# A change to a kernel

A Trainium2 kernel in Tile for eight cores. Each change is traced through the code before it is run; then its result is given, and at the end why.

## The inputs

From the reference program:

~~~python
D_MODEL = 2048
BATCH = 1
SEQ = 512
DEPTH = 1
PLE_DIM = 256
RMS_EPS = 1e-6
N_HEADS = 16
QK_NOPE_DIM = 128
QK_ROPE_DIM = 64
V_HEAD_DIM = 128
QK_HEAD_DIM = QK_NOPE_DIM + QK_ROPE_DIM
Q_LORA_RANK = 768
KV_LORA_RANK = 512
ROPE_THETA = 10000.0
Q_BLOCK = 128
D_RNN = D_MODEL
RNN_BLOCKS = 16
RNN_BLOCK_DIM = D_RNN // RNN_BLOCKS
CONV_WIDTH = 4
LRU_C = 8.0
PEER_HEADS = 8
N_KEYS = 128
N_EXPERTS = N_KEYS * N_KEYS
PEER_QUERY_DIM = 256
PEER_HALF = PEER_QUERY_DIM // 2
PEER_TOPK = 16
PEER_CHUNK = 128
IN_SPLITS = (Q_LORA_RANK, KV_LORA_RANK, QK_ROPE_DIM, D_RNN, D_RNN, D_MODEL, D_MODEL)
IN_WIDTH = Q_LORA_RANK + KV_LORA_RANK + QK_ROPE_DIM + 2 * D_RNN + 2 * D_MODEL
kernel_name = 'hybrid_mla_rglru_peer_block'
~~~

## The kernel

This version passes the check below. Parts that the changes do not touch are left out, as marked.

~~~python
import numpy as np
import ml_dtypes
from contextlib import ExitStack
from concourse import bass, mybir
from concourse.kernels.custom_comms.mesh import (
    tile_mesh_allgather_device,
    tile_mesh_alltoall_device,
)
from concourse.libnrt import PhysicalAddress, get_dma_mask_from_physical, logical_to_physical_core_id
AX = ("core_a", "core_b", "hbm")
def input_shard_spec():
    return {
        "w_uq": (None, None, AX),
        "w_ukv": (None, None, AX),
        "q_norm": (None, AX),
        "kv_norm": (None, AX),
        "w_attn_o": (None, None, AX),
        "conv_w": (None, None, AX),
        "conv_b": (None, AX),
        "w_rg_a": (None, AX, None, None),
        "b_rg_a": (None, AX, None),
        "w_rg_x": (None, AX, None, None),
# ... lines 23 to 31 left out
def _tables():
    f32, f16, b16 = np.float32, np.float16, ml_dtypes.bfloat16
    p = np.arange(128)
    half = 32
    inv = 1.0 / (10000.0 ** (np.arange(half, dtype=f32) / half))
    ang = inv[p % half][:, None].astype(f32) * np.arange(512, dtype=f32)[None, :]
    cos = np.cos(ang).astype(f32)
    sin = np.sin(ang).astype(f32)
# ... lines 40 to 47 left out
    c16 = np.concatenate([np.eye(128, dtype=f32), pd, pr, np.full((128, 128), 1 / 16.0, f32), np.tile(p.astype(f32), (128, 1))], 1).astype(f16)
# ... lines 49 to 52 left out
    c32 = np.concatenate([blk, np.tile(np.arange(16, dtype=f32), (128, 1))], 1).astype(f32)
    io = (np.arange(8)[:, None, None] * 16 + np.arange(16)[None, None, :] + np.zeros((1, 128, 1))).astype(f32)
    return cs, c16, cb, c32, io
def kernel(tc, ins, outs):
    nc = tc.nc
    B16, F16, F32, U32 = mybir.dt.bfloat16, mybir.dt.float16, mybir.dt.float32, mybir.dt.uint32
    ALU = mybir.AluOpType
    ACT = mybir.ActivationFunctionType
    AXL = mybir.AxisListType
    G = [list(range(8))]
    out = outs[0]
    ds = bass.ds
    V, S, P_, T = nc.vector, nc.scalar, nc.gpsimd, nc.tensor
# ... lines 66 to 78 left out
    def bank(shape=None, dt=F32, name="b"):
        return ps.tile(shape or [128, 512], dt, tag="b", name=name)
    cnt = [0]
    def evac(o, i, scale=None):
        cnt[0] += 1
        if cnt[0] % 2:
            if scale is None:
                V.tensor_copy(o, i)
            else:
                V.tensor_scalar(out=o, in0=i, scalar1=scale, scalar2=None, op0=ALU.mult)
        else:
            if scale is None:
                S.copy(o, i)
            else:
                S.activation(o, i, ACT.Copy, scale=scale)
    SP, PE = mybir.EngineType.SP, mybir.EngineType.PE
    ms = ExitStack()
    ms.enter_context(tc.manual_schedule(engines={SP, PE}))
    c16 = con.tile([128, 640], F16, name="c16")
    cb = con.tile([128, 512], B16, name="cb")
    gn = con.tile([16, 128], B16, name="gn")
    sync.dma_start(out=cb[:, 0:128], in_=d_cb[:, 0:128])
    sync.dma_start(out=gn[:], in_=ins["attn_norm"][0].rearrange("(k p) -> k p", p=128))
    wrm = con.tile([128, 512], B16, name="wrm")
# ... lines 103 to 107 left out
    for t in range(4):
        x_ = big.tile([128, 2048], B16, tag=f"s{12 + t}", name=f"x{t}")
# ... lines 110 to 113 left out
    pid = nc.sync.partition_id()
    c32 = con.tile([128, 144], F32, name="c32")
    io = con.tile([128, 16], F32, name="io")
    gl = con.tile([8, 3, 256], B16, name="gl")
    S.preload_act_table_set("exp_and_others")
    id16, pd16, pr16, inv32, iota128 = (c16[:, i * 128:(i + 1) * 128] for i in range(5))
    idb, maskb, oneb, selb = (cb[:, i * 128:(i + 1) * 128] for i in range(4))
    blk, iota16 = c32[:, 0:128], c32[:, 128:144]
    hown = con.tile([128, 4, 256], F32, name="hown")
    xp = con.tile([128, 16, 64], F16, name="xp")
    prjT = con.tile([128, 16, 64], F16, name="prjT")
    one1p = con.tile([128, 1], F32, name="one1p")
    P_.memset(one1p[:], 1.0)
    mhalf = con.tile([128, 4], F32, name="mhalf")
    P_.memset(mhalf[:], -0.5)
    def rsqrt_small(dst, src, n):
        S.activation(dst, src, ACT.Ln)
        S.activation(dst, dst, ACT.Exp, scale=-0.5)
# ... lines 132 to 139 left out
    gb3 = con.tile([128, 3, 256], B16, name="gb3")
    def gains():
        for i in range(3):
            pb = bank([128, 256])
            T.matmul(pb[:], lhsT=selb[0:8, :], rhs=gl[:, i, :], start=True, stop=True)
            S.copy(gb3[:, i, :], pb[:])
    def own_stats(pool, ts, pin=lambda i: i):
        n = len(ts)
        ss = pool.tile([128, 4], F32, name="ssn", bufs=2)
        for t in ts:
            jk = pool.tile([128, 256], F16, name="jk", bufs=2)
            pin(S.activation(jk[:], hown[:, t, :], ACT.Square, accum_out=ss[:, t - ts[0]:t - ts[0] + 1]))
        pb = bank([128, 4])
        T.matmul(pb[:, 0:n], lhsT=blk, rhs=ss[:, 0:n], start=True, stop=True)
        rs = pool.tile([128, 4], F32, name="rsn", bufs=2)
        pin(V.tensor_scalar(out=rs[:, 0:n], in0=pb[:, 0:n], scalar1=1e-6, scalar2=None, op0=ALU.add))
        P_.tensor_tensor(out=rs[:, 0:n], in0=rs[:, 0:n], in1=mhalf[:, 0:n], op=ALU.pow)
        return rs
    def own_scale(pool, ts, rs, gi, dt=F16, name="xn", pin=lambda i: i):
        xn = pool.tile([128, len(ts), 256], dt, name=name, tag=f"{name}{len(ts)}")
        for i, t in enumerate(ts):
            pin(V.scalar_tensor_tensor(out=xn[:, i, :], in0=hown[:, t, :], scalar=rs[:, i:i + 1], in1=gb3[:, gi, :], op0=ALU.mult, op1=ALU.mult))
        return xn
    def own_T(xn, ts, dst, pin=lambda i: i):
        n = len(ts)
        pt = bank([128, 2, n, 128], F16)
        for h in range(2):
            for i in range(n):
                T.transpose(pt[:, h, i, :], xn[:, i, h * 128:(h + 1) * 128], id16)
        dv = dst.rearrange("p (b h) j -> p h b j", h=2)
        for h in range(2):
            pin((S.copy if h else V.tensor_copy)(dv[:, h, :, ts[0] * 16:(ts[0] + n) * 16].rearrange("p b j -> p j b"), pt[:, h].rearrange("p t (a b) -> p (t a) b", b=8)))
    def nat(ap):
        return ap.rearrange("p (r t a) -> p t r a", r=8, t=4)
    def nat_out(ap):
        return ap.rearrange("p (t r a) -> p t r a", r=8, t=4)
    uT = []
    uS = []
    def u_load(n):
        for e in range(len(uS), len(uS) + n):
            us = big.tile([128, 2048], B16, tag=f"s{e}", name=f"ut{e}")
            sync.dma_start(out=us[:], in_=ins["peer_u"][0, e * 128:(e + 1) * 128, :])
            uS.append(us)
    def u_tiles(n, pin=lambda i: i, act=False):
        for e in range(len(uT), len(uT) + n):
            us = uS[e]
            for h in range(2):
                pt = bank([128, 8, 128], B16)
                for k in range(8):
                    T.transpose(pt[:, k, :], us[:, (h * 8 + k) * 128:(h * 8 + k + 1) * 128], idb)
                pin((S.copy if h or act else V.tensor_copy)(us[:, h * 1024:(h + 1) * 1024], pt[:].rearrange("p k f -> p (k f)")))
            uT.append(us[:].rearrange("p (k f) -> p k f", k=16))
    win = ins["w_in"]
    wc = Bp.tile([128, 16, 224], B16, name="wc")
# ... lines 194 to 196 left out
    gqb = Bp.tile([96, 1], B16, name="gqb")
    sync.dma_start(out=gqb[:], in_=ins["q_norm"][0, :].rearrange("(p o) -> p o", o=1))
    gkb = Bp.tile([64, 1], B16, name="gkb")
    sync.dma_start(out=gkb[:], in_=ins["kv_norm"][0, :].rearrange("(p o) -> p o", o=1))
    wis = {}
    def win_load(gi, off):
        wi = Ap.tile([128, 16, 256], B16, name="wi", bufs=2)
        sync.dma_start(out=wi[:], in_=win[0, :, ds(pid * 256 + off, 256)].rearrange("(k p) f -> p k f", p=128))
        wis[gi] = wi
    win_load(0, 1344)
    nT = Ap.tile([128, 16, 512], F16, name="nT")
    gT = Up.tile([128, 16], F32, name="gT")
    kp = tc.keep_in_program_order
    sas = []
    dgs = []
    def x_square(t):
        sa = Up.tile([128, 1], F32, name="sa", bufs=4)
        sb_ = Up.tile([128, 1], F32, name="sb_", bufs=4)
        j1 = big.tile([128, 2048], B16, tag="s10", name="j1")
        j2 = big.tile([128, 2048], B16, tag="s11", name="j2")
        kp(S.activation(j1[:, 0:1536], xs[t][:, 0:1536], ACT.Square, accum_out=sa[:]))
        kp(V.scalar_tensor_tensor(out=j2[:, 0:512], in0=xs[t][:, 1536:2048], scalar=1.0, in1=xs[t][:, 1536:2048], op0=ALU.mult, op1=ALU.mult, accum_out=sb_[:]))
        sas.append((sa, sb_))
    def x_rms(t):
        sa, sb_ = sas[t]
        kp(V.tensor_tensor(out=sa[:], in0=sa[:], in1=sb_[:], op=ALU.add))
        kp(V.tensor_scalar(out=sa[:], in0=sa[:], scalar1=1.0 / 2048, scalar2=1e-6, op0=ALU.mult, op1=ALU.add))
        P_.tensor_tensor(out=sa[:], in0=sa[:], in1=mhalf[:, 0:1], op=ALU.pow)
    def x_diag(t):
        dg = Up.tile([128, 128], F16, name="dg", bufs=4)
        kp(V.tensor_scalar(out=dg[:], in0=id16, scalar1=sas[t][0][:], scalar2=None, op0=ALU.mult))
        dgs.append(dg)
    def x_T(t, kqs):
        for kq in kqs:
            pb = bank([128, 4, 128])
            for k in range(4):
                T.matmul(pb[:, k, :], lhsT=xs[t][:, (kq * 4 + k) * 128:(kq * 4 + k + 1) * 128], rhs=dgs[t][:], start=True, stop=True)
            if kq == 1 or (t, kq) == (3, 3):
                for k in range(4):
                    kp(S.activation(nT[:, kq * 4 + k, t * 128:(t + 1) * 128], pb[:, k, :], ACT.Copy, scale=gT[:, kq * 4 + k:kq * 4 + k + 1]))
            else:
                eng = V
                kp(eng.tensor_tensor(out=nT[:, kq * 4:kq * 4 + 4, t * 128:(t + 1) * 128], in0=pb[:],
                                   in1=gT[:, kq * 4:kq * 4 + 4].unsqueeze(2).to_broadcast([128, 4, 128]), op=ALU.mult))
# ... lines 241 to 243 left out
    pk = bank()
    def s1(pb, c0, c1, half):
        hs = slice(half * 256, half * 256 + 256)
        for k in range(16):
            T.matmul(pb[:, hs], lhsT=wc[:, k, c0:c1], rhs=nT[:, k, hs], start=(k == 0), stop=(k == 15))
# ... lines 249 to 271 left out
    cwb = Up.tile([128, 2, 4], B16, name="cwb")
    for j in range(4):
        sync.dma_start(out=cwb[:, :, j], in_=ins["conv_w"][0, j, :].rearrange("(m p) -> p m", p=128))
    vb = Up.tile([128, 8], B16, name="vb")
# ... lines 276 to 279 left out
    wra = Up.tile([128, 2, 128], B16, name="wra")
    sync.dma_start(out=wra[:], in_=ins["w_rg_a"][0].rearrange("m p f -> p m f"))
    wrx = Up.tile([128, 2, 128], B16, name="wrx")
    sync.dma_start(out=wrx[:], in_=ins["w_rg_x"][0].rearrange("m p f -> p m f"))
    cw = Up.tile([128, 2, 4], F32, name="cw")
    V.tensor_copy(cw[:], cwb[:])
    vf = Up.tile([128, 8], F32, name="vf")
    V.tensor_copy(vf[:], vb[:])
    hb = Up.tile([128, 4], F32, name="hb")
    V.tensor_scalar(out=hb[:], in0=vf[:, 2:6], scalar1=0.5, scalar2=None, op0=ALU.mult)
    lam = vf[:, 6:8]
    ab = Up.tile([128, 2], F32, name="ab")
    S.activation(ab[:], lam, ACT.Abs)
    S.activation(ab[:], ab[:], ACT.Exp, scale=-1.0)
    lp = Up.tile([128, 2], F32, name="lp")
    V.tensor_scalar(out=lp[:], in0=ab[:], scalar1=1.0, scalar2=None, op0=ALU.add)
    S.activation(lp[:], lp[:], ACT.Ln)
    rl = Up.tile([128, 2], F32, name="rl")
    V.tensor_scalar(out=rl[:], in0=lam, scalar1=-1.0, scalar2=0.0, op0=ALU.mult, op1=ALU.max)
    sp4 = Up.tile([128, 2], F32, name="sp4")
    V.tensor_tensor(out=sp4[:], in0=rl[:], in1=lp[:], op=ALU.add)
    nsp4 = Up.tile([128, 2], F32, name="nsp4")
    V.tensor_scalar(out=nsp4[:], in0=sp4[:], scalar1=-4.0, scalar2=None, op0=ALU.mult)
    V.tensor_scalar(out=sp4[:], in0=sp4[:], scalar1=4.0, scalar2=None, op0=ALU.mult)
# ... lines 304 to 309 left out
    cst = Bp.tile([128, 1024], F16, name="cst")
    sync.dma_start(out=cst[:], in_=d_cs[:, :])
    cosT, sinT = cst[:, 0:512], cst[:, 512:1024]
    gq = Bp.tile([96, 1], F32, name="gq")
    V.tensor_copy(gq[:], gqb[:])
    gk = Bp.tile([64, 1], F32, name="gk")
    V.tensor_copy(gk[:], gkb[:])
    payq = Bp.tile([96, 512], F16, name="payq")
    payk = Bp.tile([64, 512], F16, name="payk")
    pays = Bp.tile([16, 1024], F16, name="pays")
    glq = Bp.tile([128, 6, 512], F16, name="glq")
    glk = Bp.tile([128, 4, 512], F16, name="glk")
    gls = Bp.tile([128, 1024], F16, name="gls")
    V.tensor_scalar(out=payq[:], in0=pq[:], scalar1=gq[:], scalar2=None, op0=ALU.mult)
    tile_mesh_allgather_device(tc, glq[:], payq[:], "R (i j) f -> S (R i) j f", sizes={"j": 6}, replica_groups=G)
    sqq = Bp.tile([96, 512], B16, name="sqq")
    S.activation(sqq[:], pq[:], ACT.Square)
    sqk = Bp.tile([64, 512], B16, name="sqk")
    S.activation(sqk[:], pk[0:64, :], ACT.Square)
    V.tensor_scalar(out=payk[:], in0=pk[0:64, :], scalar1=gk[:], scalar2=None, op0=ALU.mult)
    tile_mesh_allgather_device(tc, glk[:], payk[:], "R (i j) f -> S (R i) j f", sizes={"j": 4}, replica_groups=G)
    krs = Bp.tile([128, 512], F16, name="krs")
    S.copy(krs[64:128, :], pk[64:128, :])
    wuq = Bp.tile([128, 6, 640], B16, name="wuq")
    sync.dma_start(out=wuq[:, :, 0:384], in_=ins["w_uq"][0].rearrange("(p r) f -> p r f", r=6))
    wukv = Bp.tile([128, 4, 512], B16, name="wukv")
    sync.dma_start(out=wukv[:], in_=ins["w_ukv"][0].rearrange("(p r) f -> p r f", r=4))
    for d_, s_, w_ in ((384, 160, 32), (416, 128, 32), (448, 352, 32), (480, 320, 32), (512, 128, 64), (576, 320, 64)):
        P_.tensor_copy(wuq[:, :, d_:d_ + w_], wuq[:, :, s_:s_ + w_])
    bgb = Up.tile([128, 4], B16, name="bgb")
    bgt = ins["b_gate"][0].rearrange("(g c p) -> c p g", g=2, p=128)
    sync.dma_start(out=bgb[:, 0:2], in_=ins["b_gate"][0, ds(pid * 256, 256)].rearrange("(m p) -> p m", p=128))
    sync.dma_start(out=bgb[:, 2:4], in_=ins["b_gate"][0, ds(pid * 256 + 2048, 256)].rearrange("(m p) -> p m", p=128))
    bgh = Up.tile([128, 4], F32, name="bgh")
    V.tensor_scalar(out=bgh[:], in0=bgb[:], scalar1=0.5, scalar2=None, op0=ALU.mult)
    xr = Cp.tile([128, 2, 516], F16, name="xr")
    V.memset(xr[:, :, 0:4], 0.0)
    gy = Cp.tile([128, 2, 512], F16, name="gy")
    tha = Cp.tile([128, 2, 512], F16, name="tha")
    thr = Cp.tile([128, 2, 512], F16, name="thr")
    def win_chain(gi, m, half, st):
        if half == 0:
            st[gi, m] = bank()
        pb = st[gi, m]
        for k in range(half * 8, half * 8 + 8):
            T.matmul(pb[:], lhsT=wis[gi][:, k, m * 128:(m + 1) * 128], rhs=nT[:, k, :], start=(k == 0), stop=(k == 15))
        if half == 0:
            return
        if gi == 0:
            V.tensor_copy(xr[:, m, 4:516], pb[:])
        elif gi == 1:
            kp(S.activation(gy[:, m, :], pb[:], ACT.Gelu_apprx_tanh))
        else:
            dst = tha if gi == 2 else thr
            S.activation(dst[:, m, :], pb[:], ACT.Tanh, bias=bgh[:, (gi - 2) * 2 + m:(gi - 2) * 2 + m + 1], scale=0.5)
    wst = {}
    win_load(2, 5440)
    win_load(3, 7488)
    xo = Up.tile([128, 4, 256], B16, name="xo")
    for t in range(4):
        sync.dma_start(out=xo[:, t, :], in_=ins["x"][0, ds(pid * 16 + t * 128, 16), :].rearrange("a (b c) -> (a b) c", c=256))
    P_.tensor_copy(hown[:], xo[:])
    sync.dma_start(out=io[:], in_=d_io[ds(pid, 1), :, :].rearrange("o p f -> (o p) f"))
    u_load(4)
    wpq = Qp.tile([128, 16, 256], B16, name="wpq", tag="wq")
    sync.dma_start(out=wpq[:], in_=ins["w_peer_q"][0].rearrange("(k p) f -> p k f", p=128))
    win_chain(0, 0, 0, wst)
    psq = bank([16, 512])
    T.matmul(psq[:], lhsT=oneb[0:96, 0:16], rhs=sqq[:], start=True, stop=True)
    V.tensor_scalar(out=pays[:, 0:512], in0=psq[:], scalar1=1.0 / 768, scalar2=None, op0=ALU.mult)
    psk = bank([16, 512])
    T.matmul(psk[:], lhsT=oneb[0:64, 0:16], rhs=sqk[:], start=True, stop=True)
    V.tensor_scalar(out=pays[:, 512:1024], in0=psk[:], scalar1=1.0 / 512, scalar2=None, op0=ALU.mult)
    tile_mesh_allgather_device(tc, gls[:], pays[:], "R k f -> S (R k) f", replica_groups=G)
    win_chain(0, 0, 1, wst)
    for gi, m in ((0, 1), (1, 0)):
        for half in range(2):
            win_chain(gi, m, half, wst)
    prq = bank()
    prk = bank()
    T.matmul(prq[:], lhsT=inv32, rhs=gls[:, 0:512], start=True, stop=True)
    T.matmul(prk[:], lhsT=inv32, rhs=gls[:, 512:1024], start=True, stop=True)
    rq = Bp.tile([128, 512], F32, name="rq")
    rk = Bp.tile([128, 512], F32, name="rk")
    V.tensor_scalar(out=rq[:], in0=prq[:], scalar1=1e-6, scalar2=None, op0=ALU.add)
    V.tensor_scalar(out=rk[:], in0=prk[:], scalar1=1e-6, scalar2=None, op0=ALU.add)
    kp(S.preload_act_table_set("natural_log_exp_and_others"))
    kp(S.activation(rq[:], rq[:], ACT.Ln))
    kp(S.activation(rk[:], rk[:], ACT.Ln))
    kp(S.activation(rq[:], rq[:], ACT.Exp, scale=-0.5))
    kp(S.activation(rk[:], rk[:], ACT.Exp, scale=-0.5))
    for half in range(2):
        win_chain(1, 1, half, wst)
    ypay = Up.tile([128, 2, 512], F16, name="ypay")
    tiny = con.tile([128, 1], F32, name="tiny")
    V.memset(tiny[:], 1e-18)
    rt = {}
    for m in range(2):
        xc, xc16, th, ti, tt_, dn = (big.tile([128, 2048] if n_ == "xc16" else [128, 1024], F16 if n_ == "xc16" else F32, tag=f"s{4 + m * 6 + i_}", name=f"{n_}{m}")[:, 0:512] for i_, n_ in enumerate(("xc", "xc16", "th", "ti", "tt", "dn")))
        aa = th
        rt[m] = (xc, ti, aa, tt_, dn)
        V.tensor_scalar(out=xc[:], in0=xr[:, m, 4:516], scalar1=cw[:, m, 3:4], scalar2=vf[:, m:m + 1], op0=ALU.mult, op1=ALU.add)
        for j in (2, 1, 0):
            V.scalar_tensor_tensor(out=xc[:], in0=xr[:, m, 1 + j:513 + j], scalar=cw[:, m, j:j + 1], in1=xc[:], op0=ALU.mult, op1=ALU.add)
        V.tensor_copy(xc16[:], xc[:])
        pa = bank()
        T.matmul(pa[:], lhsT=wra[:, m, :], rhs=xc16[:], start=True, stop=True)
        tc.keep_in_program_order(S.activation(th[:], pa[:], ACT.Tanh, bias=hb[:, m:m + 1], scale=0.5))
        px = bank()
        T.matmul(px[:], lhsT=wrx[:, m, :], rhs=xc16[:], start=True, stop=True)
        tc.keep_in_program_order(S.activation(ti[:], px[:], ACT.Tanh, bias=hb[:, 2 + m:3 + m], scale=0.5))
        tc.keep_in_program_order(S.activation(tt_[:], th[:], ACT.Tanh, bias=sp4[:, m:m + 1], scale=sp4[:, m:m + 1]))
# ... lines 422 to 427 left out
    def rg_tail(m):
        xc, ti, aa, tt_, dn = rt[m]
        V.tensor_tensor(out=tt_[:], in0=tt_[:], in1=dn[:], op=ALU.subtract)
        S.activation(tt_[:], tt_[:], ACT.Exp, scale=0.5)
        V.memset(tt_[:, 0:1], 1.0)
        V.scalar_tensor_tensor(out=ti[:], in0=ti[:], scalar=1.0, in1=xc[:], op0=ALU.add, op1=ALU.mult)
        V.scalar_tensor_tensor(out=tt_[:], in0=tt_[:], scalar=0.5, in1=ti[:], op0=ALU.mult, op1=ALU.mult)
        V.tensor_tensor_scan(out=dn[:], data0=aa[:], data1=tt_[:], initial=0.0, op0=ALU.mult, op1=ALU.add)
        V.tensor_tensor(out=ypay[:, m, :], in0=dn[:], in1=gy[:, m, :], op=ALU.mult)
    kp(S.preload_act_table_set("exp_and_others"))
    qn = Cp.tile([128, 2, 512], F16, name="qn")
    qcols = (0, 192)
    for h in range(2):
        pb = bank()
        for r in range(6):
            T.matmul(pb[:], lhsT=wuq[:, r, qcols[h]:qcols[h] + 128], rhs=glq[:, r, :], start=(r == 0), stop=(r == 5))
        V.tensor_tensor(out=qn[:, h, :], in0=pb[:], in1=rq[:], op=ALU.mult)
# ... lines 445 to 450 left out
    t1 = Bp.tile([128, 512], F32, name="t1")
    t2 = Bp.tile([128, 512], F32, name="t2")
    V.tensor_tensor(out=t1[:], in0=pe[:], in1=cosT, op=ALU.mult)
    V.tensor_tensor(out=t2[:], in0=pr[:], in1=sinT, op=ALU.mult)
    V.tensor_tensor(out=t1[:], in0=t1[:], in1=t2[:], op=ALU.add)
    qpe = Cp.tile([128, 512], F16, name="qpe")
    V.tensor_tensor(out=qpe[:], in0=t1[:], in1=rq[:], op=ALU.mult)
    pkd = bank()
    T.matmul(pkd[:], lhsT=pd16[64:128, :], rhs=krs[64:128, :], start=True, stop=True)
    pkr = bank()
    T.matmul(pkr[:], lhsT=pr16[64:128, :], rhs=krs[64:128, :], start=True, stop=True)
    t1 = Bp.tile([128, 512], F32, name="t1")
    t2 = Bp.tile([128, 512], F32, name="t2")
    V.tensor_tensor(out=t1[:], in0=pkd[:], in1=cosT, op=ALU.mult)
    V.tensor_tensor(out=t2[:], in0=pkr[:], in1=sinT, op=ALU.mult)
    kpe = Cp.tile([128, 512], F16, name="kpe")
    V.tensor_tensor(out=kpe[:], in0=t1[:], in1=t2[:], op=ALU.add)
    kn = Cp.tile([128, 2, 512], F16, name="kn")
    for h in range(2):
        pb = bank()
        for r in range(4):
            T.matmul(pb[:], lhsT=wukv[:, r, h * 256:h * 256 + 128], rhs=glk[:, r, :], start=(r == 0), stop=(r == 3))
        V.tensor_tensor(out=kn[:, h, :], in0=pb[:], in1=rk[:], op=ALU.mult)
    rkT = Bp.tile([128, 4], F32, name="rkT")
    prt = bank([128, 4])
    one1 = con.tile([1, 1], F32, name="one1")
    V.memset(one1[:], 1.0)
    for t in range(4):
        T.matmul(prt[:, t:t + 1], lhsT=rk[0:1, t * 128:(t + 1) * 128], rhs=one1[:], start=True, stop=True)
    V.tensor_copy(rkT[:], prt[:])
    vt = Cp.tile([128, 4, 256], F16, name="vt")
    wv = wukv[:].rearrange("p r (h c) -> p r h c", h=2)[:, :, :, 128:256]
    for t in range(4):
        pb = bank([128, 256])
        for r in range(4):
            T.matmul(pb[:], lhsT=glk[:, r, t * 128:(t + 1) * 128], rhs=wv[:, r], start=(r == 0), stop=(r == 3))
        V.tensor_scalar(out=vt[:, t, :], in0=pb[:], scalar1=rkT[:, t:t + 1], scalar2=None, op0=ALU.mult)
# ... lines 488 to 492 left out
    yg = Ep.tile([128, 8, 1024], F16, name="yg", tag="yg")
    wro = Ep.tile([128, 16, 256], B16, name="wro", tag="wro")
    sync.dma_start(out=wro[:], in_=ins["w_rnn_o"][0].rearrange("(k p) f -> p k f", p=128))
    u_load(8)
    SC = 192.0 ** -0.5
    opay = Dp.tile([128, 2, 512], F16, name="opay")
    PTs = [Dp.tile([128, 4, 512], F16, name=f"PT{h}") for h in range(2)]
    def att_a(h, i):
# ... lines 501 to 505 left out
        mx = Dp.tile([128, 1], F32, name="mx", bufs=3)
        V.reduce_max(out=mx[:], in_=sps[:, 0:n], axis=AXL.X)
        nm = Dp.tile([128, 1], F32, name="nm", bufs=3)
        V.tensor_scalar(out=nm[:], in0=mx[:], scalar1=-SC, scalar2=None, op0=ALU.mult)
        pr_ = Dp.tile([128, 512], F16, name="pr_", bufs=3)
        l = Dp.tile([128, 1], F32, name="l", bufs=3)
        S.activation(pr_[:, 0:n], sps[:, 0:n], ACT.Exp, bias=nm[:], scale=SC, accum_out=l[:])
        li = Dp.tile([128, 1], F32, name="li", bufs=3)
        V.reciprocal(li[:], l[:])
        pn = Dp.tile([128, 512], F16, name="pn", bufs=3)
        V.tensor_scalar(out=pn[:, 0:n], in0=pr_[:, 0:n], scalar1=li[:], scalar2=None, op0=ALU.mult)
        return pn
    def att_b(h, i, pn):
        ptp = bank([128, 4, 128], F16)
        for j in range(i + 1):
            T.transpose(ptp[:, j, :], pn[:, j * 128:(j + 1) * 128], id16)
        evac(PTs[h][:, 0:i + 1, i * 128:(i + 1) * 128], ptp[:, 0:i + 1, :])
    def att_pv(h):
        po = bank()
        for j in range(4):
            T.matmul(po[:, j * 128:512], lhsT=vt[:, j, h * 128:(h + 1) * 128], rhs=PTs[h][:, j, j * 128:512], start=(j == 0), stop=(j == 3))
        evac(opay[:, h, :], po[:])
    gains()
    fillers = [lambda gi=gi, m=m, half=half: win_chain(gi, m, half, wst) for gi in (2, 3) for m in range(2) for half in range(2)]
    fillers += [lambda: u_tiles(1)] * 2
    steps = [(h, i) for h in range(2) for i in range(4)]
    pend = None
    for h, i in steps:
# ... lines 534 to 541 left out
        if (h, i) == (0, 3):
            tile_mesh_allgather_device(tc, yg[:], ypay[:].rearrange("p h t -> p (h t)"), "R p f -> S p R f", replica_groups=G)
        if (h, i) == (1, 1):
            att_pv(0)
# ... lines 546 to 551 left out
    og = Ep.tile([128, 8, 1024], F16, name="og")
    tile_mesh_allgather_device(tc, og[:], opay[:].rearrange("p h t -> p (h t)"), "R p f -> S p R f", replica_groups=G)
    Dst.close()
    ast.close()
# ... lines 556 to 558 left out
    wao = Fp.tile([128, 16, 256], B16, name="wao")
    sync.dma_start(out=wao[:], in_=ins["w_attn_o"][0].rearrange("(k p) f -> p k f", p=128))
    wo = Ep.tile([128, 2, 2048], B16, name="wo", tag="wro")
    sync.dma_start(out=wo[:], in_=ins["w_out"][0].rearrange("(k p) f -> p k f", p=128))
    u_load(4)
    z = Fp.tile([128, 2, 512], F16, name="z")
# ... lines 565 to 567 left out
    for src, w, th_, nm_ in ((ygv, wro, thr, "zb"), (ogv, wao, tha, "za")):
        for m in range(2):
            zz = Fp.tile([128, 512], F32, name=nm_, bufs=2)
            pb = bank()
            for k in range(16):
                T.matmul(pb[:], lhsT=w[:, k, m * 128:(m + 1) * 128], rhs=src[:, k // 2, k % 2, :], start=(k == 0), stop=(k == 15))
            V.scalar_tensor_tensor(out=zz[:], in0=th_[:, m, :], scalar=1.0, in1=pb[:], op0=ALU.add, op1=ALU.mult)
            zt[nm_, m] = zz
    for m in range(2):
        V.tensor_tensor(out=z[:, m, :], in0=zt["za", m][:], in1=zt["zb", m][:], op=ALU.add)
    def exchange(pool, part, rb):
        rc = pool.tile([128, 8, 256], F16, name="rc", bufs=rb)
        tile_mesh_alltoall_device(tc, rc[:], part[:], "R (S a) (b c) -> S (a b) R c", sizes={"c": 256}, replica_groups=G)
        return rc
    def reduce_add(pool, rc, t, pin=lambda i: i, eng=None, nb=1):
        s1 = pool.tile([128, 4, 256], F16, name="s1", bufs=1)
        pin(V.tensor_tensor(out=s1[:], in0=rc[:, 0:4, :], in1=rc[:, 4:8, :], op=ALU.add))
        s2 = pool.tile([128, 2, 256], F16, name="s2", bufs=nb)
        pin(V.tensor_tensor(out=s2[:], in0=s1[:, 0:2, :], in1=s1[:, 2:4, :], op=ALU.add))
        s3 = pool.tile([128, 256], F32, name="s3", bufs=nb)
        if eng is None:
            eng = V
        else:
            pin = lambda i: i
        pin(eng.tensor_tensor(out=s3[:], in0=s2[:, 0, :], in1=s2[:, 1, :], op=ALU.add))
        pin(eng.tensor_tensor(out=hown[:, t, :], in0=hown[:, t, :], in1=s3[:], op=ALU.add))
    parts = Ep.tile([128, 4, 2048], F16, name="parts", tag="yg")
    rcs = []
    for t in range(4):
        part = parts[:, t, :]
        for n in range(4):
            pb = bank()
            for m in range(2):
                T.matmul(pb[:], lhsT=z[:, m, t * 128:(t + 1) * 128], rhs=wo[:, m, n * 512:(n + 1) * 512], start=(m == 0), stop=(m == 1))
            if n % 2:
                kp(S.activation(part[:, n * 512:(n + 1) * 512], pb[:], ACT.Copy, scale=0.5))
            else:
                kp(V.tensor_scalar(out=part[:, n * 512:(n + 1) * 512], in0=pb[:], scalar1=0.5, scalar2=None, op0=ALU.mult))
        rcs.append(exchange(Dp, part, 4))
    ss = Dp.tile([128, 4], F32, name="ss4")
    def square(t):
        jk = Dp.tile([128, 256], F16, name="jk", bufs=2)
        kp(S.activation(jk[:], hown[:, t, :], ACT.Square, accum_out=ss[:, t:t + 1]))
    def stats(ts):
        n = len(ts)
        pb = bank([128, 4])
        T.matmul(pb[:, 0:n], lhsT=blk, rhs=ss[:, ts[0]:ts[0] + n], start=True, stop=True)
        rs = Dp.tile([128, 4], F32, name="rsn", bufs=2)
        kp(V.tensor_scalar(out=rs[:, 0:n], in0=pb[:, 0:n], scalar1=1e-6, scalar2=None, op0=ALU.add))
        P_.tensor_tensor(out=rs[:, 0:n], in0=rs[:, 0:n], in1=mhalf[:, 0:n], op=ALU.pow)
        return rs
    def pe_add(t):
        pb = bank([128, 256])
        for r in range(8):
            T.matmul(pb[:], lhsT=id16, rhs=rcs[t][:, r, :], start=(r == 0), stop=(r == 7))
        kp(V.tensor_tensor(out=hown[:, t, :], in0=hown[:, t, :], in1=pb[:], op=ALU.add))
        square(t)
    ta, tb = range(3), range(3, 4)
# ... lines 626 to 634 left out
    u_tiles(1, kp)
    xna = own_scale(Dp, ta, rsa, 0, pin=kp)
    xnb = own_scale(Dp, tb, rsb, 0, pin=kp)
    own_T(xna, ta, xp[:], kp)
    own_T(xnb, tb, xp[:], kp)
    u_tiles(16 - len(uT))
    Dst.close()
    Est.close()
    cst_.close()
    L = es.enter_context(tc.sbuf_pool(name="L", bufs=1, reuse_waits="tile"))
    L1st = ExitStack()
    L1 = L1st.enter_context(tc.sbuf_pool(name="L1", bufs=1, reuse_waits="tile"))
    Gp = L1st.enter_context(tc.sbuf_pool(name="Gp", bufs=1, reuse_waits="tile"))
    Kst = ExitStack()
    X = Kst.enter_context(tc.sbuf_pool(name="X", bufs=1, reuse_waits="tile"))
    xnT = X.tile([128, 8, 16, 64], F16, name="xnT")
    tile_mesh_allgather_device(tc, xnT[:].rearrange("p r k j -> p r (k j)"), xp[:].rearrange("p k j -> p (k j)"), "R p f -> S p R f", replica_groups=G)
    acts = [L1.tile([128, 16, 128], F16, name=f"act{q}", tag=f"act{q}") for q in range(4)]
    tg = L1.tile([128, 3, 512], F16, name="tg")
    i1r = L1.tile([128, 512], F16, name="i1r")
    i2r = L1.tile([128, 512, 4], F16, name="i2r")
    K = Kst.enter_context(tc.sbuf_pool(name="K", bufs=1, reuse_waits="tile"))
    sk = K.tile([128, 2, 128], B16, name="sk")
    sync.dma_start(out=sk[:], in_=ins["peer_subkeys"][0, 0].rearrange("c n d -> n c d"))
    skT = K.tile([128, 2, 128], B16, name="skT")
    pt = bank([128, 2, 128], B16)
    for c in range(2):
        T.transpose(pt[:, c, :], sk[:, c, :], idb)
    V.tensor_copy(skT[:], pt[:])
    pp = K.tile([64, 256], B16, name="pp")
    for t in range(4):
        sync.dma_start(out=pp[t * 16:(t + 1) * 16, :], in_=ins["p"][0, 0, ds(pid * 16 + t * 128, 16), :])
    wpp = Qp.tile([128, 2, 2048], B16, name="wpp", tag="wq")
    sync.dma_start(out=wpp[:], in_=ins["w_ple_proj"][0].rearrange("(k p) f -> p k f", p=128))
    vL = L1.tile([128, 6, 2048], B16, name="vL", tag="vL")
    vts = [vL[:, e, :] for e in range(6)]
    for e in range(6):
        sync.dma_start(out=vts[e], in_=ins["peer_v"][0, e * 128:(e + 1) * 128, :])
    qT = K.tile([128, 2, 512], F16, name="qT")
    scr1 = Gp.tile([128, 2048], F32, name="scr1", tag="oh", bufs=2)
    scr2 = Gp.tile([128, 2048], F32, name="scr2", tag="oh", bufs=2)
    for c in range(2):
        pb = bank()
        for k in range(16):
            T.matmul(pb[:], lhsT=wpq[:, k, c * 128:(c + 1) * 128], rhs=xnT[:, :, k, :], start=(k == 0), stop=(k == 15))
        V.tensor_copy(nat_out(qT[:, c, :]), nat(pb[:]))
    sc = scr1[:, 0:1024].rearrange("p (c t n) -> p c t n", c=2, t=4)
    for c in range(2):
        pb = bank([128, 4, 128])
        for t in range(4):
            T.matmul(pb[:, t, :], lhsT=qT[:, c, t * 128:(t + 1) * 128], rhs=skT[:, c, :], start=True, stop=True)
        S.copy(sc[:, c], pb[:])
    def phase1(e, each=lambda: None):
        pb = bank()
        for k in range(16):
            T.matmul(pb[:], lhsT=uT[e][:, k, :], rhs=xnT[:, :, k, :], start=(k == 0), stop=(k == 15))
            each()
        for q in range(4):
            S.activation(acts[q][:, e, :].rearrange("p (r a) -> p r a", a=16), nat(pb[:])[:, q], ACT.Gelu_apprx_tanh)
    tv = K.tile([128, 2, 4, 16], F32, name="tv")
    tix = K.tile([128, 2, 4, 16], U32, name="tix")
    NEG = -3.0e38
    for t in range(4):
        for c in range(2):
            s2 = scr2[:, 128 * (t % 2):128 * (t % 2) + 128]
            V.max(out=tv[:, c, t, 0:8], in_=sc[:, c, t, :])
            V.max_index(out=tix[:, c, t, 0:8], in_max=tv[:, c, t, 0:8], in_values=sc[:, c, t, :])
            V.match_replace(out=s2[:], in_to_replace=tv[:, c, t, 0:8], in_values=sc[:, c, t, :], imm_value=NEG)
            V.max(out=tv[:, c, t, 8:16], in_=s2[:])
            V.max_index(out=tix[:, c, t, 8:16], in_max=tv[:, c, t, 8:16], in_values=s2[:])
# ... lines 705 to 707 left out
    for t in range(4):
        V.tensor_tensor(out=cand[:, t], in0=tv[:, 0, t, :].unsqueeze(2).to_broadcast([128, 16, 16]),
                        in1=tv[:, 1, t, :].unsqueeze(1).to_broadcast([128, 16, 16]), op=ALU.add)
    bv = K.tile([128, 4, 16], F32, name="bv")
    bx = K.tile([128, 4, 16], U32, name="bx")
# ... lines 713 to 715 left out
        V.max(out=bv[:, t, 0:8], in_=cf)
        V.max_index(out=bx[:, t, 0:8], in_max=bv[:, t, 0:8], in_values=cf)
        V.match_replace(out=s2[:], in_to_replace=bv[:, t, 0:8], in_values=cf, imm_value=NEG)
        V.max(out=bv[:, t, 8:16], in_=s2[:])
        V.max_index(out=bx[:, t, 8:16], in_max=bv[:, t, 8:16], in_values=s2[:])
    kk = K.tile([128, 2, 64], U32, name="kk")
    bxf = bx[:].rearrange("p t k -> p (t k)")
    V.tensor_scalar(out=kk[:, 0, :], in0=bxf, scalar1=4, scalar2=None, op0=ALU.logical_shift_right)
    V.tensor_scalar(out=kk[:, 1, :], in0=bxf, scalar1=15, scalar2=None, op0=ALU.bitwise_and)
# ... lines 725 to 734 left out
    tk = K.tile([128, 3, 64], F16, name="tk")
    V.tensor_copy(tk[:, 0:2, :], isel[:].rearrange("p c t k -> p c (t k)"))
    ge = K.tile([128, 4, 16], F32, name="ge")
    V.tensor_tensor(out=ge[:], in0=bv[:], in1=bv[:, :, 0:1].to_broadcast([128, 4, 16]), op=ALU.subtract)
    S.activation(ge[:], ge[:], ACT.Exp)
    gs = K.tile([128, 4], F32, name="gs")
    V.reduce_sum(out=gs[:], in_=ge[:], axis=AXL.X)
    V.reciprocal(gs[:], gs[:])
    V.tensor_tensor(out=tk[:, 2, :].rearrange("p (t k) -> p t k", t=4), in0=ge[:], in1=gs[:].unsqueeze(2).to_broadcast([128, 4, 16]), op=ALU.mult)
    for e in range(2):
        phase1(e)
    ppT = K.tile([128, 2, 64], B16, name="ppT")
    pt = bank([128, 2, 64], B16)
    for c in range(2):
        T.transpose(pt[:, c, :], pp[:, c * 128:(c + 1) * 128], idb[0:64, 0:64])
    S.copy(ppT[:], pt[:])
    for mh in range(2):
        pb = bank([128, 8, 64])
        for m in range(8):
            for c in range(2):
                T.matmul(pb[:, m, :], lhsT=wpp[:, c, (mh * 8 + m) * 128:(mh * 8 + m + 1) * 128], rhs=ppT[:, c, :], start=(c == 0), stop=(c == 1))
        S.activation(prjT[:, mh * 8:mh * 8 + 8, :], pb[:], ACT.Copy, scale=0.5)
    for e in range(2, 8):
        phase1(e)
    tp = K.tile([16, 3, 512], F16, name="tp")
    for kd in range(3):
        pt = bank([16, 512], F16)
        for t in range(4):
            T.transpose(pt[:, t * 128:(t + 1) * 128], tk[:, kd, t * 16:(t + 1) * 16], id16)
        evac(tp[:, kd, :], pt[:])
    tile_mesh_allgather_device(tc, tg[:].rearrange("p k t -> p (k t)"), tp[:].rearrange("p k t -> p (k t)"), "R k f -> S (R k) f", replica_groups=G)
    V.tensor_scalar(out=i1r[:], in0=tg[:, 0, :], scalar1=io[:, 0:1], scalar2=None, op0=ALU.subtract)
    for q in range(4):
        V.tensor_copy(i2r[:, q * 128:(q + 1) * 128, :], tg[:, 1, q * 128:(q + 1) * 128].unsqueeze(2).to_broadcast([128, 128, 4]))
    def gate_gen(q):
        qsl = slice(q * 128, (q + 1) * 128)
        g1 = Gp.tile([128, 16, 128], F16, name="g1", bufs=2)
        for j in range(16):
            V.tensor_scalar(out=g1[:, j, :], in0=i1r[:, qsl], scalar1=float(j), scalar2=None, op0=ALU.is_equal)
        V.tensor_tensor(out=g1[:], in0=g1[:], in1=tg[:, 2, qsl].unsqueeze(1).to_broadcast([128, 16, 128]), op=ALU.mult)
        late = []
        for g in range(4):
            oh = Gp.tile([128, 32, 128], F16, name="oh", tag="oh", bufs=2)
            V.tensor_tensor(out=oh[:].rearrange("p t (a b) -> p t a b", b=4),
                            in0=i2r[:, q * 128 + g * 32:q * 128 + (g + 1) * 32, :].unsqueeze(2).to_broadcast([128, 32, 32, 4]),
                            in1=iota128.rearrange("p (a b) -> p a b", b=4).unsqueeze(1).to_broadcast([128, 32, 32, 4]), op=ALU.is_equal)
            pg = bank([128, 32, 16])
            for t in range(32):
                T.matmul(pg[:, t, :], lhsT=oh[:, t, :], rhs=g1[:, :, g * 32 + t], start=True, stop=True)
                if t < 31:
                    yield
            gsl = slice(g * 32, (g + 1) * 32)
            pgv = pg[:].rearrange("p t i -> p i t")
            if q == 0:
                V.tensor_tensor(out=acts[q][:, 0:12, gsl], in0=acts[q][:, 0:12, gsl], in1=pgv[:, 0:12], op=ALU.mult)
                late.append((gsl, pgv))
            else:
                V.tensor_tensor(out=acts[q][:, :, gsl], in0=acts[q][:, :, gsl], in1=pgv, op=ALU.mult)
            yield
        for gsl, pgv in late:
            V.tensor_tensor(out=acts[q][:, 12:16, gsl], in0=acts[q][:, 12:16, gsl], in1=pgv[:, 12:16], op=ALU.mult)
    for e in range(8, 12):
        phase1(e)
    for i in range(10):
        v_ = big.tile([128, 2048], B16, tag=f"s{i}", name=f"v{i + 6}")
        sync.dma_start(out=v_[:], in_=ins["peer_v"][0, (i + 6) * 128:(i + 7) * 128, :])
        vts.append(v_[:])
    gen0 = gate_gen(0)
    for e in range(12, 16):
        phase1(e, lambda: (next(gen0, None), next(gen0, None)))
    for _ in gen0:
        pass
    Kst.close()
    W = L1st.enter_context(tc.sbuf_pool(name="W", bufs=1, reuse_waits="tile"))
    wgs = []
    def wg_load(wg):
        k = len(wgs)
        sync.dma_start(out=wg, in_=ins["w_ple_gate"][0, k * 128:(k + 1) * 128, :])
        wgs.append(wg)
    for k in range(6):
        wg_load(big.tile([128, 2048], B16, tag=f"s{10 + k}", name=f"wg{k}")[:])
    wgq = Qp.tile([128, 2, 2048], B16, name="wgq", tag="wq")
    for k in range(2):
        wg_load(wgq[:, k, :])
    for k in range(8, 14):
        wg_load(W.tile([128, 2048], B16, name=f"wg{k}")[:])
    x2 = xp
    T0 = range(0, 3)
    oall = []
    for q in range(4):
        nxt = gate_gen(q + 1) if q < 3 else iter(())
        pb4 = [bank(name=f"b{n}") for n in range(4)]
        for e in range(16):
            for n in range(4):
                T.matmul(pb4[n][:], lhsT=acts[q][:, e, :], rhs=vts[e][:, n * 512:(n + 1) * 512], start=(e == 0), stop=(e == 15))
                for _ in range(3):
                    next(nxt, None)
            if q == 3 and e == 1:
                for j in range(2):
                    oall.append(Gp.tile([128, 8, 2, 256], B16, name=f"oall{j}", tag="oh", bufs=2))
                    P_.memset(oall[j][:], 0.0)
            if q == 3 and e == 9:
                rs0 = own_stats(L, T0)
            if q == 3 and e == 12:
                own_T(own_scale(L, T0, rs0, 1), T0, x2[:])
        if q < 2:
            wg_load(L1.tile([128, 2048], B16, name=f"wg{14 + q}", tag=f"act{q}")[:])
        part = L.tile([128, 2048], F16, name="part")
        for n in range(4):
            evac(part[:, n * 512:(n + 1) * 512], pb4[n][:])
        rc = exchange(L, part, 1)
        if q < 3:
            reduce_add(L, rc, q)
    def ple_mm(ts, mh, mid=None):
        n = len(ts) * 16
        c0 = ts[0] * 16
        pb = bank([128, 8, n])
        for m in range(8):
            if mid and m == 6:
                mid()
            for k in range(16):
                T.matmul(pb[:, m, :], lhsT=wgs[k][:, (mh * 8 + m) * 128:(mh * 8 + m + 1) * 128], rhs=x2[:, k, c0:c0 + n], start=(k == 0), stop=(k == 15))
        return pb
    def ple_post(ts, gp, mh, pb, pin):
        n = len(ts) * 16
        c0 = ts[0] * 16
        th = L.tile([128, 8, n], F32, name="thg", tag=f"thg{n}", bufs=2)
        pin(S.activation(th[:], pb[:], ACT.Tanh, scale=0.5))
        for h in range(2):
            pin(V.scalar_tensor_tensor(
                out=gp[:, h, 0:len(ts), :].rearrange("p t (a b) -> p b (t a)", b=8)[:, mh * 4:mh * 4 + 4],
                in0=th[:].rearrange("p (b h) j -> p h b j", h=2)[:, h], scalar=1.0,
                in1=prjT[:, mh * 8:mh * 8 + 8, c0:c0 + n].rearrange("p (b h) j -> p h b j", h=2)[:, h], op0=ALU.add, op1=ALU.mult))
    def ple_T(ts, gp, pin):
        n = len(ts)
        ptb = bank([128, n, 256], F16)
        for i in range(n):
            for h in range(2):
                T.transpose(ptb[:, i, h * 128:(h + 1) * 128], gp[:, h, i, :], id16)
        hs = hown[:, ts[0]:ts[0] + n, :]
        pin(V.tensor_tensor(out=hs, in0=hs, in1=ptb[:], op=ALU.add))
    def to_rank0(pairs):
        with tc.collective(replica_groups=G, shared_outs=[d for d, _ in pairs], sems=1, alternate_barrier_sems=True) as cc:
            (recv,) = cc.sems
            for arm in tc.SwitchCoreId([mybir.EngineType.Pool], n=128):
                r = arm.logical % 8
                phys = [logical_to_physical_core_id(arm.logical - r + i, arm.node_id_4) for i in range(8)]
                masks = [get_dma_mask_from_physical(p_, phys[0]) for p_ in phys]
                root = PhysicalAddress.from_phys(phys[0], node_id=arm.node_id_4)
                for dst, src in pairs:
                    cc.remote_dma(dst[:, r], src, remote_sem=recv, pid=root.pnc, routing_id=root.rid, dma_engine_mask=masks[r])
                if r == 0:
                    cc.wait_inc(recv, len(pairs) * sum(bin(m_).count("1") for m_ in masks), acquire=[d for d, _ in pairs])
    def ple_out(ts, rs, pin):
        n = len(ts)
        o16 = own_scale(L, ts, rs, 2, B16, "o16", pin)
        parts_ = []
        for j in sorted({t // 2 for t in ts}):
            tj = [t for t in ts if t // 2 == j]
            parts_.append((oall[j][:, :, tj[0] % 2:tj[-1] % 2 + 1, :], o16[:, tj[0] - ts[0]:tj[-1] + 1 - ts[0], :]))
        to_rank0(parts_)
        for t in ts:
            sync.dma_start(out=out[0, t * 128:(t + 1) * 128, :].rearrange("(r a) (b c) -> (a b) r c", a=16, c=256),
                           in_=oall[t // 2][:, :, t % 2, :])
    T1 = range(3, 4)
    gp0 = L.tile([128, 2, 3, 128], F16, name="gp0")
    gp1 = L.tile([128, 2, 1, 128], F16, name="gp1")
    g00 = ple_mm(T0, 0)
    g01 = ple_mm(T0, 1)
    reduce_add(L, rc, 3, kp)
    ple_post(T0, gp0, 0, g00, kp)
    rs1 = own_stats(L, T1, kp)
    xn1 = own_scale(L, T1, rs1, 1, pin=kp)
    ple_post(T0, gp0, 1, g01, kp)
    own_T(xn1, T1, x2[:], kp)
    ple_T(T0, gp0, kp)
    rs0 = []
    g10 = ple_mm(T1, 0, lambda: rs0.append(own_stats(L, T0, kp)))
    g11 = ple_mm(T1, 1)
    ple_out(T0, rs0[0], kp)
    ple_post(T1, gp1, 0, g10, kp)
    ple_post(T1, gp1, 1, g11, kp)
    ple_T(T1, gp1, kp)
    ple_out(T1, own_stats(L, T1, kp), kp)
    L1st.close()
    ms.close()
    es.close()
~~~

## The check

Each version is built for the chip and then run in the instruction-level simulator with its race detector on. The run must end, and the outputs must be finite and agree with the reference within bounds. A version can fail by a data race, a semaphore race, a deadlock, NaN or inf, wrong values, a read of memory that it has not written, or a refusal by the build. The simulator fills memory that was never written with NaN and refuses most reads of bytes that still belong to an earlier tile. Tile gives a tile its slot at its first write; tiles of one tag take their slots in the order in which the code first writes them, while other ready work may be reordered; a deadlock over slots is found when the kernel is built.

## Change 1, to the kernel above

~~~diff
--- before.py
+++ after.py
@@ -1,3 +1,4 @@
+from itertools import islice
 import numpy as np
 import ml_dtypes
 from contextlib import ExitStack
@@ -385,6 +386,7 @@
     for gi, m in ((0, 1), (1, 0)):
         for half in range(2):
             win_chain(gi, m, half, wst)
+    win_chain(1, 1, 0, wst)
     prq = bank()
     prk = bank()
     T.matmul(prq[:], lhsT=inv32, rhs=gls[:, 0:512], start=True, stop=True)
@@ -398,8 +400,7 @@
     kp(S.activation(rk[:], rk[:], ACT.Ln))
     kp(S.activation(rq[:], rq[:], ACT.Exp, scale=-0.5))
     kp(S.activation(rk[:], rk[:], ACT.Exp, scale=-0.5))
-    for half in range(2):
-        win_chain(1, 1, half, wst)
+    win_chain(1, 1, 1, wst)
     ypay = Up.tile([128, 2, 512], F16, name="ypay")
     tiny = con.tile([128, 1], F32, name="tiny")
     V.memset(tiny[:], 1e-18)
@@ -595,10 +596,11 @@
     rcs = []
     for t in range(4):
         part = parts[:, t, :]
+        pbs = [bank() for n in range(4)]
+        for m, n in [(m, n) for m in range(2) for n in range(4)] if t == 0 else [(m, n) for n in range(4) for m in range(2)]:
+            T.matmul(pbs[n][:], lhsT=z[:, m, t * 128:(t + 1) * 128], rhs=wo[:, m, n * 512:(n + 1) * 512], start=(m == 0), stop=(m == 1))
         for n in range(4):
-            pb = bank()
-            for m in range(2):
-                T.matmul(pb[:], lhsT=z[:, m, t * 128:(t + 1) * 128], rhs=wo[:, m, n * 512:(n + 1) * 512], start=(m == 0), stop=(m == 1))
+            pb = pbs[n]
             if n % 2:
                 kp(S.activation(part[:, n * 512:(n + 1) * 512], pb[:], ACT.Copy, scale=0.5))
             else:
@@ -679,11 +681,6 @@
             T.matmul(pb[:], lhsT=wpq[:, k, c * 128:(c + 1) * 128], rhs=xnT[:, :, k, :], start=(k == 0), stop=(k == 15))
         V.tensor_copy(nat_out(qT[:, c, :]), nat(pb[:]))
     sc = scr1[:, 0:1024].rearrange("p (c t n) -> p c t n", c=2, t=4)
-    for c in range(2):
-        pb = bank([128, 4, 128])
-        for t in range(4):
-            T.matmul(pb[:, t, :], lhsT=qT[:, c, t * 128:(t + 1) * 128], rhs=skT[:, c, :], start=True, stop=True)
-        S.copy(sc[:, c], pb[:])
     def phase1(e, each=lambda: None):
         pb = bank()
         for k in range(16):
@@ -691,6 +688,13 @@
             each()
         for q in range(4):
             S.activation(acts[q][:, e, :].rearrange("p (r a) -> p r a", a=16), nat(pb[:])[:, q], ACT.Gelu_apprx_tanh)
+    for c in range(2):
+        if c:
+            phase1(0)
+        pb = bank([128, 4, 128])
+        for t in range(4):
+            T.matmul(pb[:, t, :], lhsT=qT[:, c, t * 128:(t + 1) * 128], rhs=skT[:, c, :], start=True, stop=True)
+        S.copy(sc[:, c], pb[:])
     tv = K.tile([128, 2, 4, 16], F32, name="tv")
     tix = K.tile([128, 2, 4, 16], U32, name="tix")
     NEG = -3.0e38
@@ -741,8 +745,7 @@
     V.reduce_sum(out=gs[:], in_=ge[:], axis=AXL.X)
     V.reciprocal(gs[:], gs[:])
     V.tensor_tensor(out=tk[:, 2, :].rearrange("p (t k) -> p t k", t=4), in0=ge[:], in1=gs[:].unsqueeze(2).to_broadcast([128, 4, 16]), op=ALU.mult)
-    for e in range(2):
-        phase1(e)
+    phase1(1)
     ppT = K.tile([128, 2, 64], B16, name="ppT")
     pt = bank([128, 2, 64], B16)
     for c in range(2):
@@ -800,8 +803,9 @@
         sync.dma_start(out=v_[:], in_=ins["peer_v"][0, (i + 6) * 128:(i + 7) * 128, :])
         vts.append(v_[:])
     gen0 = gate_gen(0)
+    first = islice(gen0, 128)
     for e in range(12, 16):
-        phase1(e, lambda: (next(gen0, None), next(gen0, None)))
+        phase1(e, lambda: (next(first, None), next(first, None), next(first, None)))
     for _ in gen0:
         pass
     Kst.close()
@@ -824,34 +828,42 @@
     for q in range(4):
         nxt = gate_gen(q + 1) if q < 3 else iter(())
         pb4 = [bank(name=f"b{n}") for n in range(4)]
-        for e in range(16):
+        tail = 12 if q == 3 else 16
+        for e in range(tail):
             for n in range(4):
                 T.matmul(pb4[n][:], lhsT=acts[q][:, e, :], rhs=vts[e][:, n * 512:(n + 1) * 512], start=(e == 0), stop=(e == 15))
                 for _ in range(3):
                     next(nxt, None)
             if q == 3 and e == 1:
                 for j in range(2):
-                    oall.append(Gp.tile([128, 8, 2, 256], B16, name=f"oall{j}", tag="oh", bufs=2))
-                    P_.memset(oall[j][:], 0.0)
-            if q == 3 and e == 9:
+                    ob = Gp.tile([128, 2, 8, 256], B16, name=f"oall{j}", tag="oh", bufs=2)
+                    P_.memset(ob[:], 0.0)
+                    oall += [ob[:, 0], ob[:, 1]]
+            if q == 3 and e == 8:
                 rs0 = own_stats(L, T0)
-            if q == 3 and e == 12:
+            if q == 3 and e == 11:
                 own_T(own_scale(L, T0, rs0, 1), T0, x2[:])
         if q < 2:
             wg_load(L1.tile([128, 2048], B16, name=f"wg{14 + q}", tag=f"act{q}")[:])
         part = L.tile([128, 2048], F16, name="part")
         for n in range(4):
-            evac(part[:, n * 512:(n + 1) * 512], pb4[n][:])
+            for e in range(tail, 16):
+                T.matmul(pb4[n][:], lhsT=acts[q][:, e, :], rhs=vts[e][:, n * 512:(n + 1) * 512], start=False, stop=(e == 15))
+            if q == 3 and n == 3:
+                V.tensor_copy(part[:, 1536:1792], pb4[n][:, 0:256])
+                S.copy(part[:, 1792:2048], pb4[n][:, 256:512])
+            else:
+                evac(part[:, n * 512:(n + 1) * 512], pb4[n][:])
         rc = exchange(L, part, 1)
         if q < 3:
             reduce_add(L, rc, q)
-    def ple_mm(ts, mh, mid=None):
+    def ple_mm(ts, mh, mid={}):
         n = len(ts) * 16
         c0 = ts[0] * 16
         pb = bank([128, 8, n])
         for m in range(8):
-            if mid and m == 6:
-                mid()
+            if m in mid:
+                mid[m]()
             for k in range(16):
                 T.matmul(pb[:, m, :], lhsT=wgs[k][:, (mh * 8 + m) * 128:(mh * 8 + m + 1) * 128], rhs=x2[:, k, c0:c0 + n], start=(k == 0), stop=(k == 15))
         return pb
@@ -874,42 +886,43 @@
         hs = hown[:, ts[0]:ts[0] + n, :]
         pin(V.tensor_tensor(out=hs, in0=hs, in1=ptb[:], op=ALU.add))
     def to_rank0(pairs):
-        with tc.collective(replica_groups=G, shared_outs=[d for d, _ in pairs], sems=1, alternate_barrier_sems=True) as cc:
-            (recv,) = cc.sems
+        with tc.collective(replica_groups=G, shared_outs=[d for d, _ in pairs], sems=len(pairs), alternate_barrier_sems=True) as cc:
             for arm in tc.SwitchCoreId([mybir.EngineType.Pool], n=128):
                 r = arm.logical % 8
+                if r == 0:
+                    cc.wait_entry_barrier(synchronizes=[d for d, _ in pairs])
                 phys = [logical_to_physical_core_id(arm.logical - r + i, arm.node_id_4) for i in range(8)]
                 masks = [get_dma_mask_from_physical(p_, phys[0]) for p_ in phys]
                 root = PhysicalAddress.from_phys(phys[0], node_id=arm.node_id_4)
-                for dst, src in pairs:
-                    cc.remote_dma(dst[:, r], src, remote_sem=recv, pid=root.pnc, routing_id=root.rid, dma_engine_mask=masks[r])
-                if r == 0:
-                    cc.wait_inc(recv, len(pairs) * sum(bin(m_).count("1") for m_ in masks), acquire=[d for d, _ in pairs])
+                for recv, (dst, src) in zip(cc.sems, pairs):
+                    if r:
+                        cc.remote_dma(dst[:, r], src, remote_sem=recv, pid=root.pnc, routing_id=root.rid, dma_engine_mask=masks[r])
+                    else:
+                        cc.wait_inc(recv, sum(bin(m_).count("1") for m_ in masks[1:]), acquire=[dst])
     def ple_out(ts, rs, pin):
-        n = len(ts)
         o16 = own_scale(L, ts, rs, 2, B16, "o16", pin)
-        parts_ = []
-        for j in sorted({t // 2 for t in ts}):
-            tj = [t for t in ts if t // 2 == j]
-            parts_.append((oall[j][:, :, tj[0] % 2:tj[-1] % 2 + 1, :], o16[:, tj[0] - ts[0]:tj[-1] + 1 - ts[0], :]))
-        to_rank0(parts_)
+        for i, t in enumerate(ts):
+            pin(S.copy(oall[t][:, 0, :], o16[:, i, :]))
+        to_rank0([(oall[t][:], o16[:, i, :]) for i, t in enumerate(ts)])
         for t in ts:
-            sync.dma_start(out=out[0, t * 128:(t + 1) * 128, :].rearrange("(r a) (b c) -> (a b) r c", a=16, c=256),
-                           in_=oall[t // 2][:, :, t % 2, :])
+            sync.dma_start(out=out[0, t * 128:(t + 1) * 128, :].rearrange("(r a) (b c) -> (a b) r c", a=16, c=256), in_=oall[t][:])
     T1 = range(3, 4)
     gp0 = L.tile([128, 2, 3, 128], F16, name="gp0")
     gp1 = L.tile([128, 2, 1, 128], F16, name="gp1")
     g00 = ple_mm(T0, 0)
-    g01 = ple_mm(T0, 1)
-    reduce_add(L, rc, 3, kp)
+    pb = bank([128, 256])
+    for r in range(8):
+        T.matmul(pb[:], lhsT=id16, rhs=rc[:, r, :], start=(r == 0), stop=(r == 7))
+    kp(V.tensor_tensor(out=hown[:, 3, :], in0=hown[:, 3, :], in1=pb[:], op=ALU.add))
+    rs1 = []
+    g01 = ple_mm(T0, 1, {3: lambda: rs1.append(own_stats(L, T1, kp))})
     ple_post(T0, gp0, 0, g00, kp)
-    rs1 = own_stats(L, T1, kp)
-    xn1 = own_scale(L, T1, rs1, 1, pin=kp)
+    xn1 = own_scale(L, T1, rs1[0], 1, pin=kp)
+    own_T(xn1, T1, x2[:], kp)
     ple_post(T0, gp0, 1, g01, kp)
-    own_T(xn1, T1, x2[:], kp)
     ple_T(T0, gp0, kp)
     rs0 = []
-    g10 = ple_mm(T1, 0, lambda: rs0.append(own_stats(L, T0, kp)))
+    g10 = ple_mm(T1, 0, {6: lambda: rs0.append(own_stats(L, T0, kp))})
     g11 = ple_mm(T1, 1)
     ple_out(T0, rs0[0], kp)
     ple_post(T1, gp1, 0, g10, kp)
~~~

### Trace

**Step 1. Hunks in order.**
- Import of `islice`: a Python name only.
- `win_chain(1, 1, 0, wst)` moves ahead of `prq`, and half 1 stays behind the Exps: one tag-`b` bank is held longer.
- Partials of `z` by `wo`: four banks `pbs` per t, with m outermost at t=0.
- `sc` scoring moves behind `def phase1`, with `phase1(0)` between c=0 and c=1: `scr1`, `acts[q][:, 0, :]`.
- `first = islice(gen0, 128)`, three pulls per k.
- q=3: `tail = 12`, stats at e=8, `own_T` at e=11, the last four e run per bank, the last bank's evacuation is split. `oall` becomes four views of two `oh` tiles.
- `ple_mm` takes a dict `mid`.
- `to_rank0`: one semaphore per pair, rank 0 sends nothing, explicit entry wait. `ple_out` copies its own slice locally.
- Tail: rank sum of `rc` on PE, T1 stats inside `g01`, `own_T` earlier.

**Step 2. Early half chain.** Does half 1 still accumulate into the right bank? `st[gi, m] = bank()` runs only at half 0, and half 1 takes `pb = st[gi, m]` with k=8..15, `start=(k == 0)` false, `stop` at 15. `prq` and `prk` are other tiles, hence other banks, so their start flags clear nothing here. The Trainium skill's PSUM page limits the clear to one bank. The chain needs `wis[1]` and `nT`, which chain (1,0) just before it also reads. Closed.

**Step 3. Partials.** At t=0 PE writes banks 0..3 with m=0 (start), then 0..3 with m=1 (stop). Four open groups sit in four banks. m=1 waits for `z[:, 1]`, which Vector makes from `zt["za", 1]` and `zt["zb", 1]`; their matmuls precede on PE, so no cycle. First-write order is n=0,1,2,3 for each t. At t=1 n is outermost, and banks of t=0 return after the pinned evacuations, none of which depends on a later PE instruction. Each `pb = pbs[n]` evacuates its own columns. Closed.

**Step 4. `phase1(0)` early.** Are its operands written? `uT[0]` comes from `u_tiles`, `xnT` was already read by the `qT` matmuls, and `acts` is created above. It uses its own bank, and four Gelu activations write `acts[0..3][:, 0, :]`. Slot `s0` is retaken by `v6` only after `for e in range(8, 12)`. Later calls are e=1, 2..7, 8..11, 12..15, so each e runs once. `sc[:, 1]` is still copied before the `V.max` calls that read it. No fault.

**Step 5. The generator count.** One g yields after t=0..30 (31 times) and once after its multiply: 32. Four g give 128. `islice(gen0, 128)` stops there without entering the `late` loop. Pulls offered are 4·16·3 = 192, and surplus ones return None. First trip: e=12, k=0 allocates `g1`, `oh`, `pg0`. e=12 spends 48 pulls, e=13 reaches 96, and e=14 finishes at its 11th k. Could `late` then be traced before `phase1(15)`'s Gelu, reading `acts[0][:, 15]` unwritten? No: `for _ in gen0` runs after the e loop, which is what the limit secures.

**Step 6. Banks there.** First-write order: pb12, pg0, pg1, pb13, pg2, pb14, pg3, pb15. That is eight tiles. The four `pg` are held until `late`, which waits for Gelu 15, hence for pb15. Can pb15 be refused a bank? pb12 and pb13 are released by Gelus that need only earlier matmuls, so at most six need be live. The pool's `bufs` line is left out. The hardware has eight banks. The pb4 banks come after, and `late` needs no later PE work. For `oh` with two slots, each is freed by matmuls already ahead on PE, and `scr1`/`scr2` have their last reads in the top-k part. No cycle appears.

**Step 7. q=3 loop.** e=0..11 interleaves four banks, then e=12..15 per bank with `start=False` and stop at 15, so every (e, n) occurs once. e=8 and e=11 lie inside `range(12)`, so `rs0` and `x2` are produced. `own_stats` needs `hown[0..2]`; `reduce_add(L, rc, 2)` is traced before q=3 and depends on no q=3 matmul. Its bank and the transpose bank are other tiles: 4 + 2 live. For q<2 the tail range is empty, so `wg_load` into `act{q}` still follows the last read.

Is the split evacuation a collision? `V.tensor_copy(... pb4[n][:, 0:256])` and `S.copy(... 256:512)` read the same bank from two engines, which the PSUM page calls an error even for two reads. Tile orders any same-bank pair of two engines within one tensor, so they are serialized. The destinations 1536:1792 and 1792:2048 cover the quarter.

**Step 8. `oall`.** `ob` is 2·8·256·2 = 8192 bytes per partition, as `oh` is 32·128·2. The memset covers all of it. `oall` holds ob0[:,0], ob0[:,1], ob1[:,0], ob1[:,1] for t=0..3. `oall[t][:]` is [128, 8, 256], matching `(a b) r c` with r=8, c=256. `dst[:, r]` and `o16[:, i, :]` are both [128, 256], bfloat16.

**Step 9. `to_rank0`.** T0: three pairs, three semaphores; T1: one. Root waits per semaphore for `masks[1:]`, and ranks 1..7 each send once per pair, so the counts agree: seven masks summed, self excluded. Column 0 is written by `S.copy(oall[t][:, 0, :], ...)`, traced before the collective. Peers write columns 1..7, disjoint. Can a peer write precede root's memset? The destinations are in `shared_outs`, so entry readiness follows root's earlier writes. Rank 0, which has lost its sends, takes the barrier through `cc.wait_entry_barrier(synchronizes=...)`. Each output DMA follows `acquire=[dst]`. T1's `oall[3]` shares ob1 with `oall[2]`, but at other bytes. Other ranks read memset zeros plus their own slice, all written. Whether their output is compared is not printed; gathering everything onto rank 0 makes rank 0 the meaningful one.

**Step 10. Tail order.** PE: g00, eight `id16` matmuls on `rc`, g01 with the T1 stats at m=3, `own_T`, `ple_T`, g10 with the T0 stats at m=6, g11. ACT pinned: Square T1, tanh g00, own_T copy, tanh g01, Square T0, the three slice copies, tanh g10. The Square waits for Vector's add, which waits for `pb`, ahead of g01. Tanh g10 comes after copies that need `rs0`, whose matmul sits within g10 and does not wait for that tanh. No cycle. `rc` and `id16` are both F16, [128,128] by [128,256], and the sum is fp32. The stats inside g01 use another bank. `x2` columns 48:64 are written while g01 reads 0:48: disjoint. `rs1[0]` exists because `ple_mm` calls the lambda as it traces.

**Step 11. Weighing.** No place leads to a failure. The riskiest new access is the peers' remote write into root's `oall` views without a root self-send. It is closed by `shared_outs`, the explicit entry wait and `cc.wait_inc(recv, ...masks[1:]..., acquire=[dst])`. The remaining doubt is the collective helper's treatment of two views of one tile. The forecast is a pass.

Verdict before the run: it passes the check (chance of passing: 82 in 100).

### Result

The version passed the check.

## Why change 1 passed

A near version read memory that it had not written, or went out of bounds:

~~~text
concourse.bass_interp.WorkerFailure: Worker process crashed during simulation: 1 (exit code 1), 2 (exit code 1), 3 (exit code 1), 4 (exit code 1), 5 (exit code 1), 6 (exit code 1), 7 (exit code 1), 8 (exit code 1)
Worker 1 raised RuntimeError: Attempt to read data for sbuf tensor act0_1673 (id: 205) accessed memory that's potentially conflicting with
- parts_1197 (line 594, id: 190)
(The other workers' errors are in this exception's `raised`, and on stderr.)
~~~

From that version to this one:

~~~diff
--- before.py
+++ after.py
@@ -1,2 +1,3 @@
+from itertools import islice
 import numpy as np
 import ml_dtypes
@@ -803,6 +804,7 @@
         vts.append(v_[:])
     gen0 = gate_gen(0)
+    first = islice(gen0, 128)
     for e in range(12, 16):
-        phase1(e, lambda: (next(gen0, None), next(gen0, None), next(gen0, None)))
+        phase1(e, lambda: (next(first, None), next(first, None), next(first, None)))
     for _ in gen0:
         pass
~~~

The fragile place is gate_gen(0), traced inside the last phase1 calls. Each g yields 31 times plus once, so four give 128; the next pull enters `for gsl, pgv in late`, which has no yield and reads `acts[q][:, 12:16, gsl]`. The kernel before change 1 pulled twice per k: 4·16·2 = 128, so the loop ran only in `for _ in gen0`. Change 1 offers 4·16·3 = 192 pulls; `first = islice(gen0, 128)` holds the generator at the 128th yield until all four phase1 calls are traced.

The near version lacks that line. Calls 12 and 13 use 96 pulls; in call 14, k=10 makes pulls 127 to 129, and the 129th traces the late multiplies ahead of the Gelu writes of `acts[0][:, 14]` and `acts[0][:, 15]`. Tile takes dependencies from trace order, so nothing makes the read wait for those writes. Those bytes still held `parts`, and the message names act0_1673 against parts_1197. It names no instruction; the late multiply is the likely reader, since only the islice lines differ. The deciding counts come from the code, the stale-read rule from the check and the message.

On a chip. No chip run of this version is shown, and a pass in the simulator leaves that open.

The trace in hindsight. Step 5 decided it: 128 yields, 192 pulls, and the limit that keeps the late loop behind the e loop. It asks only about `acts[0][:, 15]`; without the limit column 14 is unwritten too. Step 9's "Root waits per semaphore" is false: `cc.wait_inc` only declares the counts, and root's later accesses to the `acquire=[dst]` buffers wait. Step 10's "`x2` columns 48:64 are written while g01 reads 0:48" is false, though harmless: by its own PE order the transposes of `own_T` follow g01, so the copies into columns 48:64 come after those reads. Step 11 ranks the remote writes riskiest, while the near version broke at step 5's place. Step 6 rested on the left-out pool `bufs` line. The pass settles for the simulator the doubts over banks, over two views of one `oh` tile, and over rank 0 without a self-send.

To carry over. When a change alters how often a generator is pulled inside a loop that emits the writes, count pulls against yields and check that code after the last yield is not traced before the writes it reads.
